# A change to a kernel

A Trainium2 kernel in raw Bass. Each change is traced through the code before it is run; then its result is given, and at the end why.

## The inputs

From the reference program:

~~~python
D_MODEL = 1024
BATCH = 1
SEQ = 256
DEPTH = 2
N_MIXERS = 2
MLA_HEADS = 8
MLA_Q_RANK = 384
MLA_KV_RANK = 256
MLA_NOPE_DIM = 128
MLA_ROPE_DIM = 64
MLA_V_DIM = 128
ROPE_THETA = 10000.0
MOBA_HEADS = 8
MOBA_HEAD_DIM = D_MODEL // MOBA_HEADS
MOBA_BLOCK = 256
MOBA_TOP_K = 3
REL_BUCKETS = 32
REL_MAX_DISTANCE = 1024
D_FF = 4 * D_MODEL
Q_BLOCK = 128
RMS_EPS = 1e-6
N_MLA_LAYERS = (DEPTH + 1) // 2
N_MOBA_LAYERS = DEPTH // 2
DEPTH_2 = 1
GRID_W = 64
CTX_LEN = 256
EPS = 1e-6
NA_HEADS = 8
HEAD_DIM = 64
NA_WIDTH = NA_HEADS * HEAD_DIM
NA_ROWS = 8
NA_COLS = 16
SSD_HEADS = 8
SSD_HEAD_DIM = 64
SSD_WIDTH = SSD_HEADS * SSD_HEAD_DIM
SSD_GROUPS = 2
SSD_STATE = 128
SSD_CONV = 3
SSD_CHUNK = 128
GN = SSD_GROUPS * SSD_STATE
XBC_WIDTH = SSD_WIDTH + 2 * GN
MIX_WIDTH = NA_WIDTH + SSD_WIDTH
IN_WIDTH = 3 * NA_WIDTH + SSD_WIDTH + XBC_WIDTH + 2 * SSD_HEADS
D_FF_2 = 2816
FFN_CONV = 3
_drawn_inputs = setup_inputs
def setup_inputs(seed=0):
    out = dict(first_inputs(seed))
    for name, value in second_inputs(seed + 1).items():
        if name != "x":
            out[name + "_2"] = value
    return out
def setup_inputs(seed=0):
    import zlib
    import numpy as np
    out = dict(_drawn_inputs(seed))
    spreads = {}
    factors = {'mla_q_a_norm': 5.154,
     'mla_kv_a_norm': 3.461,
     'mla_q_nope_norm': 5.835,
     'mla_q_rope_norm': 8.0,
     'mla_k_nope_norm': 7.248,
     'mla_k_rope_norm': 8.0,
     'moba_q_norm': 8.0,
     'moba_k_norm': 8.0,
     'ctx_2': 5.284,
     'ada_b_2': 4.563,
     'norm1_w_2': 3.671,
     'rpb_2': 8.0,
     'ssd_conv_b_2': 57.518,
     'a_log_2': 3.469,
     'ssd_d_2': 64.0,
     'ssd_norm_w_2': 5.502,
     'norm2_w_2': 3.37,
     'ffn_conv_b_2': 35.345}
    for name, (base, spread) in spreads.items():
        noise = np.random.default_rng([zlib.crc32(name.encode()), seed]).standard_normal(out[name].shape)
        drawn = base * np.exp(spread * noise) if base else spread * noise
        out[name] = __import__('jax').numpy.asarray(drawn.astype(out[name].dtype))
    for name, factor in factors.items():
        out[name] = (out[name] * factor).astype(out[name].dtype)
    return out
~~~

## The kernel

This version passes the check below. Parts that the changes do not touch are left out, as marked.

~~~python
import math
from contextlib import ExitStack
import numpy as np
import concourse.bass as bass
from concourse import mybir
F32 = mybir.dt.float32
F32R = mybir.dt.float32r
I32 = mybir.dt.int32
ALU = mybir.AluOpType
ACT = mybir.ActivationFunctionType
AX = mybir.AxisListType
P = 128
T = 256
D = 1024
KD = D // P
# ... lines 16 to 104 left out
GC, GU, RELEASED, SU = plan()
# ... lines 106 to 120 left out
DECAY = (1, 2, 4, 5, 7, 8, 10, 11)
SEGMENTS = [("G", 0), ("G", 1), ("K", 1), ("F", 0), ("G", 2), ("G", 3), ("F", 1), ("G", 4), ("G", 5), ("F", 2), ("G", 6),
# ... lines 123 to 147 left out
def repeated(ap, at, n):
    return bass.AP(ap.tensor, ap.offset + at, [list(ap.ap[0]), [0, n]])
def program(nc, weights, x_in, ctx_in, cols_in, rows_in, consts_in, pos_col_in, t5_pos_in, t5_cols_in, rpb_in, c_dram,
            final_dram, t5_dram, out):
    with ExitStack() as stack:
        def sbuf(name, shape, dt=F32):
            return stack.enter_context(nc.sbuf_tensor(name, shape, dt))
        def sem(name):
            return stack.enter_context(nc.semaphore(name))
        raw = sbuf("raw", [P, 2, SLOT])
        split = sbuf("split", [P, 2, 2, SLOT], F32R)
        acts = sbuf("acts", [P, 2, 2, 2048], F32R)
        x = sbuf("x", [P, 2, D])
        work = sbuf("work", [P, 6144])
        bias = sbuf("bias", [P, 4352])
        gates = sbuf("gates", [P, 2, D])
        arena = sbuf("arena", [P, 14336])
        cols = sbuf("cols", [P, CA[None]])
        rows = sbuf("rows", [P, RA[None]])
        consts = sbuf("consts", [P, KA[None]])
        stat = sbuf("stat", [P, 384])
        half = sbuf("half", [P, 48])
# ... lines 170 to 175 stand in the diff
        modr = sbuf("modr", [P, 64])
        ps = [stack.enter_context(nc.psum_tensor(f"bank{i}", [P, 512], F32)) for i in range(8)]
        def col(name, a=0, n=None):
            n = COLS[name] - a if n is None else n
# ... lines 180 to 183 left out
        def const(name, a=0, n=None):
            n = CONSTS[name] - a if n is None else n
            return consts[:, KA[name] + a:KA[name] + a + n]
# ... lines 187 to 195 left out
        ada_junk = view(arena, 4096, 2, D)
        c_rows = view(arena, 10240, 2, D)
        ident = const("ident")
        q0 = view(arena, 0, 2, H * 192)
        kv = view(arena, 3072, 2, H * 256)
        qnT = view(arena, 7168, H, T)
        knT = view(arena, 9216, H, T)
        qpT = view(arena, 11264, 4, T)
        kpT = view(arena, 12288, T), view(arena, 12800, T)
        kpe2 = view(arena, 12544, 2, 128)
        proj = view(arena, 7168, 2, 704)
        in_w = view(arena, 8576, KD * 384), view(arena, 8576 + KD * 384, KD * 320)
        uq_w = [view(arena, a, 3 * 512) for a in (3072, 4608, 8576)]
        cT = gates[:, :, :].rearrange("p a b -> p (a b)")[:, 0:1280]
        posb, t5d = bias[:, 3072:3520], bias[:, 3776:3808]
        qkv = view(arena, 0, 2, 3 * D)
        q1T = view(arena, 6144, H, T)
        k1T = view(arena, 8192, H, T)
        relu_t = view(arena, 0, 2, 512)
        square_t = view(arena, 1024, 2, 512)
        ctx = view(work, 0, 2, D)
        nqk = view(arena, 0, 2, 2 * NA)
        nv = view(arena, 2048, 2, NA)
        ncv = view(arena, 3072, 2, NA)
        sz = view(arena, 4096, 2, NA)
        nqT = view(arena, 5120, 4, T), view(arena, 8192, 4, T)
        nkT = view(arena, 6144, 4, 2 * T)
        BT = view(arena, 8192, 2, 2 * T)
        CT = view(arena, 9216, 2, T)
        xsr = view(arena, 9728, 2, NA)
# ... lines 226 to 232 stand in the diff
        xsT = view(work, 4096, 4, 2 * T)
        xw = view(work, 2048, 2, 2, NA)
        yrow = view(work, 4096, 2, NA)
        h0T = view(work, 5120, 2, NA)
        gact = view(arena, 1024, 2, T)
        prod_t = view(arena, 2048, 2, T)
        final = arena[:, 8192:8192 + D]
        def raw_down(d):
            at = {KF2 - 2: 6144, KF2 - 1: 7168}.get(d, 4096 + D * (d % 2))
            return arena[:, at:at + D]
# ... lines 243 to 248 left out
        t5_rows = bias[:, 0:T5N]
# ... lines 250 to 263 left out
        zeros_ready = sem("zero_rows_ready")
# ... lines 265 to 278 left out
        small_ready = sem("small_ready")
        small_free = [sem(f"small_free{i}") for i in range(4)]
# ... lines 281 to 289 left out
        ada_in = [sem(f"ada_in{i}") for i in range(2)]
        ada_used, mod_ready = sem("ada_used"), sem("modulation_ready")
        means_ready, roots_ready = sem("means_ready"), sem("roots_ready")
# ... lines 293 to 299 stand in the diff
        w_summed = sem("mask_diagonals_summed")
        w_mat, y_used, nqk_ready = sem("mask_matrix_ready"), sem("mask_matrix_used"), sem("nqk_rotated")
        glu_mid, glu_act = sem("glu_centre"), sem("glu_activated")
# ... lines 303 to 305 left out
        def sbank(u):
            return ps[4 + u % 4]
# ... lines 308 to 311 left out
        def small_out(eng, u):
            eng.wait_ge(small_ready, u + 1)
        def small_gone(eng, u):
            eng.wait_ge(small_free[u % 4], u // 4 + 1)
# ... lines 316 to 318 left out
            def step(self, ins):
                ins.then_inc(self.sem, 1)
                self.n += 1
            def settle(self):
                self.eng.wait_ge(self.sem, self.n + self.turn)
# ... lines 324 to 328 left out
        seq_c, unit_c = causal_order()
        first_w, steps_w, unit_w = grid_order()
        def window_unit(kind, i):
# ... lines 332 to 337 stand in the diff
            kind, value = RELEASED[c]
            semaphore = {"gemm": gemm_ready, "down": down_used, "small": small_ready}[kind]
            eng.wait_ge(semaphore, value if i is None else per * i + value)
# ... lines 341 to 359 left out
        def _(sp):
            sp.dma_start(x[:, :, :], x_in).then_inc(x_in_sb, 16)
            def load(name, j, i=None, pitch=0):
# ... lines 363 to 366 left out
                src = w[at] if i is None else w[pitch * i + at]
                sp.dma_start(raw[:, c % 2, 0:w.shape[2]], src).then_inc(w_loaded[c % 2], 16)
# ... lines 369 to 375 left out
            def load_mlp(name, turns, first=0):
                for j in range(first, 3):
                    load(name, j)
                if not first:
                    sp.wait_ge(small_ready, SU["att0"] + 24)
# ... lines 381 to 421 left out
            sp.dma_start(bias[:, 0:4096], rpb_in).then_inc(rpb_loaded, 16)
# ... lines 423 to 456 left out
        def _(pool):
            pool.memset(half[:, :], -0.5).then_inc(pool_step, 1)
            pool.wait_ge(pool_step, 1)
            pool.memset(bias[:, 4096:4352], 0.0).then_inc(bias_zeros, 1)
# ... lines 461 to 484 left out
            for j in (10, 11):
                ada_load(j, bias)
            roots(11, 12)
            for j in range(12, 24):
# ... lines 489 to 495 stand in the diff
            small_out(pool, SU["cb"] + 1)
            pool.memset(nqT[1][0:64], 0.0).then_inc(zeros_ready, 1)
            pool.wait_ge(zeros_ready, 3)
            for h in range(H):
                pool.wait_ge(w_mat, h + 1)
                diagonal, other = (bass.AP(Wm.tensor, Wm.offset + 768 * (h % 2) + a, [list(Wm.ap[0]), [256, 2], [1, P]])
                                   for a in (0, 384))
                pool.tensor_tensor(diagonal, diagonal, other, ALU.add).then_inc(w_summed, 1)
            roots(14, len(ROOTS))
        @block.tensor
        def _(pe):
            def small_start(u):
                if u >= 4:
                    pe.wait_ge(small_free[u % 4], u // 4)
# ... lines 510 to 520 left out
            def flip(u, pieces, large=False):
                (gemm_start if large else small_start)(u)
                for at, src in pieces:
                    k, m = src.shape[0], src.shape[1]
                    ins = pe.transpose((gbank if large else sbank)(u)[0:m, at:at + k], src, ident[0:k, 0:k])
                ins.then_inc(gemm_ready if large else small_ready, 1)
# ... lines 527 to 587 left out
            def mlp(name, norm, steps, tiles, turns, after=None, then=None):
# ... lines 589 to 596 left out
                def down(n, s, i=None):
# ... lines 598 to 600 left out
                    for half_ in range(2):
                        for t in range(2):
# ... lines 603 to 608 left out
                            if i is None and s == steps - 1:
                                ins.then_inc(small_ready, 1)
# ... lines 611 to 629 left out
            def t5_products(b):
                pe.wait_ge(t5_inds, b + 1)
                for j in range(2):
# ... lines 633 to 640 left out
                    ins.then_inc(small_ready, 1)
            def causal_attention(name, scores, value, count, beside):
                for kind, h in seq_c:
# ... lines 644 to 651 left out
                    else:
# ... lines 653 to 656 left out
                        pe.matmul(sbank(u)[:, P:T], value(1, h), pt[:, T:384], start=False, stop=True)\
                            .then_inc(small_ready, 1)
# ... lines 659 to 750 left out
            def scores0(u, h):
# ... lines 752 to 755 left out
                pe.matmul(b[:, T:384], qpT[:, h // 2, 0:P], kpT[h % 2][:, 0:P], start=False, stop=True)\
                    .then_inc(small_ready, 1)
# ... lines 758 to 804 left out
            def scores1(u, h):
                b = sbank(u)
                pe.matmul(b[:, 0:T], q1T[:, h, P:T], k1T[:, h, :], start=True, stop=True)
                pe.matmul(b[:, T:384], q1T[:, h, 0:P], k1T[:, h, 0:P], start=True, stop=True)\
                    .then_inc(small_ready, 1)
# ... lines 810 to 814 left out
            def gate_rows(g):
                u = GU["gates"] + g
                gemm_start(u)
                for m in range(4):
                    ins = pe.matmul(gbank(u)[:, P * m:P * m + P], repeated(modr[:, :], 16 + 24 * (g // 2) + 4 * (g % 2) + m, P),
                                    ident, start=True, stop=True)
# ... lines 821 to 867 left out
            for j in range(2):
# ... lines 869 to 871 left out
                if j == 0:
                    gemm_gone(pe, GU["dt"])
                    small_start(SU["dtrow"])
                    for n in range(4):
                        ins = pe.transpose(sbank(SU["dtrow"])[:, 16 * n:16 * n + 16], cum[:, P * n:P * n + P],
                                           ident[0:16, 0:16])
                    ins.then_inc(small_ready, 1)
# ... lines 879 to 884 left out
            dA = lambda t: stat[:, 160 + 16 * t:176 + 16 * t]
            def cumulative():
                pe.wait_ge(dA_ready, 1)
# ... lines 888 to 903 stand in the diff
                b = sbank(u)
                for n, (parts) in enumerate((
                        [("after", 0), ("ones", 1)], [("before", 0)], [("after", 1)], [("before", 1), ("ones", 0)])):
                    for m, (tri, t) in enumerate(parts):
                        ins = pe.matmul(b[:, 16 * n:16 * n + 16], const(tri), dA(2 + t), start=m == 0,
                                        stop=m == len(parts) - 1)
                ins.then_inc(small_ready, 1)
            def context_states():
                small_gone(pe, SU["brow"])
                pe.wait_ge(xw_ready, 4)
                for d in range(2):
# ... lines 915 to 920 left out
                    ins.then_inc(small_ready, 1)
            def state_products():
                for g in range(2):
# ... lines 924 to 928 left out
                    ins.then_inc(small_ready, 1)
# ... lines 930 to 954 left out
            def segment_start(kind, i):
                n = SEGMENTS.index((kind, i))
                if n:
                    pe.wait_ge(seg_free, n)
                else:
                    gemm_gone(pe, ku + 2)
            def grid_work(kind, i):
                if kind == "S":
                    u = window_unit(kind, i)
                    h, t = i // 2, i % 2
                    if i == 8:
                        pe.wait_ge(seg_free, SEGMENTS.index(("K", 1)) + 1)
                    small_start(u)
                    pe.matmul(sbank(u)[:, :], nqT[h % 2][:, h // 2, t * P:(t + 1) * P], nkT[:, h // 2, :],
                              start=True, stop=True).then_inc(small_ready, 1)
# ... lines 970 to 973 left out
                elif kind == "O":
                    a = 64 * (i % 2)
                    for t in range(2):
                        small_gone(pe, window_unit("P", 2 * i + t))
# ... lines 978 to 983 left out
                        val = (nv if k < 2 else ncv)[:, k % 2, i * 64:(i + 1) * 64]
                        ins = pe.matmul(pair_bank[a:a + 64, 0:T], val, pt[:, k, :], start=k == 0, stop=k == 3)
                    if i % 2:
# ... lines 987 to 996 stand in the diff
                    for at, src_ in key_pieces(i):
                        ins = pe.transpose(seg_bank[:, at:at + P], src_, ident)
                    ins.then_inc(seg_ready, 1)
                elif kind == "F":
                    t, d = i // 2, i % 2
                    segment_start(kind, i)
                    for g in range(2):
                        ins = pe.matmul(seg_bank[:, g * 256:(g + 1) * 256], CT[:, g, t * P:(t + 1) * P],
                                        h0T[:, d, g * 256:(g + 1) * 256], start=True, stop=True)
                    ins.then_inc(seg_ready, 1)
                else:
# ... lines 1008 to 1012 left out
                    for t, parts in enumerate(([(0, 0), (512, 1)], [(128, 0), (256, 1)])):
                        for m, (at, tile) in enumerate(parts):
# ... lines 1015 to 1020 left out
            for u in range(SU["nq"], SU["nq"] + 2):
                small_gone(pe, u)
            small_gone(pe, SU["nk"])
# ... lines 1024 to 1029 left out
            pe.wait_ge(zeros_ready, 3)
# ... lines 1031 to 1051 left out
            pe.wait_ge(seg_free, len(SEGMENTS))
# ... lines 1053 to 1081 left out
            def down(s, i=None):
# ... lines 1083 to 1085 left out
                for t in range(2):
                    for half_ in range(2):
# ... lines 1088 to 1090 left out
                        if i is None and s == KF2 - 1:
                            ins.then_inc(small_ready, 1)
# ... lines 1093 to 1106 left out
        def _(act):
# ... lines 1108 to 1127 left out
            def empty(u, dst, n=512, scale=None, a=0):
                gemm_out(act, u)
                src = gbank(u)[:, a:a + n]
                copy(dst, src, scale).then_inc(gemm_free[u % 4], 1)
            def small_empty(u, dst, n=512, scale=None):
                small_out(act, u)
                copy(dst, sbank(u)[:, 0:n], scale).then_inc(small_free[u % 4], 1)
# ... lines 1135 to 1138 left out
            def pair_empty(u, dst, scale=None):
                small_out(act, u)
                copy(dst, halves(u), scale).then_inc(small_free[u % 4], 1)
# ... lines 1142 to 1198 left out
            def t5_evict(b):
                for j in range(2):
                    u, at = t5_unit(b, j), 384 * (2 * b + j)
                    small_out(act, u)
                    act.activation(t5_rows[:, at:at + 384], sbank(u)[:, 0:384], ACT.Identity, bias=t5c[:, 65:66])\
                        .then_inc(small_free[u % 4], 1)
            def latents_out(u, first, count):
# ... lines 1206 to 1209 left out
                ins.then_inc(small_free[u % 4], 1)
# ... lines 1211 to 1247 left out
            copy(kpT[1][64:128], sbank(SU["kpe"])[64:128, 0:T]).then_inc(small_free[SU["kpe"] % 4], 1)
# ... lines 1249 to 1258 left out
            def causal_attention(name, count, beside):
                def probabilities(h):
                    b = h % 2
                    act.wait_ge(max_ready, count + h + 1)
                    for tile, a, n in ((1, 0, 256), (0, 256, 128)):
                        ins = act.activation(att[:, 1024 + 512 * b + a:1024 + 512 * b + a + n],
                                             att[:, 512 * b + a:512 * b + a + n], ACT.Exp,
                                             bias=stat[:, 56 + 2 * b + tile:57 + 2 * b + tile],
# ... lines 1267 to 1293 left out
            def square_relu(name, beside=None, peel=0):
                def hidden(s, i=None):
                    u = GU[name] + s
                    act.activation(relu_t[:, s % 2, :], gbank(u)[:, :], ACT.Relu).then_inc(gemm_free[u % 4], 1)
# ... lines 1298 to 1316 left out
            with act.Fori(0, 2) as i:
                for j in range(4):
                    used(c0 + j, i, 4)
                    for m in range(j - 1, j + 1) if j % 2 else ():
# ... lines 1321 to 1323 left out
                        act.activation(att[:, 512 * (m % 2):512 * (m % 2) + 512], gbank(u)[:, :], ACT.Square,
                                       scale=stat[:, m % 2:m % 2 + 1]).then_inc(sq_ready, 1)
# ... lines 1326 to 1370 left out
            def softplus():
                act.wait_ge(sp_abs, 1)
                act.activation(tmp(2), tmp(1), ACT.Exp, scale=-1.0).then_inc(sp_exp, 1)
# ... lines 1374 to 1379 stand in the diff
                    softplus()
                used(GC["xs"] + j)
                for n in (2 * j, 2 * j + 1):
                    u, y, m = conv_units[n]
                    gemm_out(act, u)
                    act.activation(y, gbank(u)[:, 0:m], ACT.Identity, scale=col("conv_w", 3 * n + 1, 1),
                                   bias=col("conv_b", n, 1)).then_inc(conv_mid, 1)
                for n in (2 * j, 2 * j + 1):
                    u, y, m = conv_units[n]
                    gemm_gone(act, u)
                    act.activation(y, y, ACT.Silu).then_inc(conv_act, 1)
# ... lines 1391 to 1397 stand in the diff
            for n, dst in enumerate((xsr[:, 0], xsr[:, 1], cxsr[:, 0], cxsr[:, 1])):
                small_empty(SU["xsrow"] + n, dst)
            used(GC["z"])
# ... lines 1401 to 1415 left out
            for n in range(2):
# ... lines 1417 to 1419 left out
                copy(pair(nqT[1], n)[64:128], halves(u)[64:128], 0.125).then_inc(small_free[u % 4], 1)
# ... lines 1421 to 1424 left out
            for i in range(2 * H + 1):
                if i < 2 * H:
                    u = window_unit("S", i)
                    act.wait_ge(max_ready, 2 * H + i + 1)
# ... lines 1429 to 1438 stand in the diff
                    pair_out(2)
                if i:
                    h, t = (i - 1) // 2, (i - 1) % 2
                    u = window_unit("P", i - 1)
                    small_out(act, u)
                    copy(view(att, 2048 + 1024 * (h % 2), 4, T)[:, :, t * P:(t + 1) * P], halves(u, 4, P))\
                        .then_inc(small_free[u % 4], 1)
                if i == 2:
                    segment_out(act, "K", 1)
                    copy(pair(nkT, 1), seg_bank[:, :].rearrange("p (a b) -> p a b", a=2)).then_inc(seg_free, 1)
# ... lines 1449 to 1476 left out
            def glu(s, i=None):
# ... lines 1478 to 1481 left out
                act.activation(gact[:, b, :], gbank(u)[:, 0:T], ACT.Identity, scale=w, bias=bb).then_inc(glu_mid, 1)
# ... lines 1483 to 1501 left out
            for t in range(2):
                for half_ in range(2):
                    n, a = 2 * half_ + t, 512 * half_
                    act.wait_ge(small_ready, SU["d2"] + 2 * t + half_ + 1)
# ... lines 1506 to 1508 left out
        def _(v):
# ... lines 1510 to 1543 left out
            def split_lo(c, i=None, pitch=0):
                v.wait_ge(hi_ready, c + 1 if i is None else pitch * i + (c + 1))
                n = chunk_width(c)
                v.tensor_tensor(split[:, c % 2, 1, 0:n], raw[:, c % 2, 0:n], split[:, c % 2, 0, 0:n].bitcast(F32),
                                ALU.subtract).then_inc(lo_ready, 1)
# ... lines 1549 to 1554 left out
            def cols_scale(name, n, gain, shift=None, large=False):
# ... lines 1556 to 1559 left out
                src = (gbank if large else sbank)(u)[:, :].rearrange("p (a b) -> p a b", a=4)
                g = spread(gain[:, k:k + 4], 1, P)
                if shift is None:
                    v.tensor_tensor(dst, src, g, ALU.mult).then_inc(free, 1)
                else:
                    step(v.tensor_tensor(dst, src, g, ALU.mult))
                    settle()
                    v.tensor_tensor(dst, dst, spread(shift[:, k:k + 4], 1, P), ALU.add).then_inc(free, 1)
            def cols_lo(name, n, which=0):
                k, t = place(name, n)
                v.wait_ge(act_hi, HI0[name] + n + 1)
                v.tensor_tensor(tokens_of(which, 1, k, t), quarters_of(n), tokens_of(which, 0, k, t).bitcast(F32),
                                ALU.subtract).then_inc(act_lo, 1)
# ... lines 1573 to 1580 left out
            def two_values(name, n, gain, shift):
# ... lines 1582 to 1590 left out
                ins.then_inc((gemm_free if large else small_free)[u % 4], 1)
# ... lines 1592 to 1597 left out
            def add_scaled(u, n):
# ... lines 1599 to 1601 left out
                v.scalar_tensor_tensor(dst, sbank(u)[:, :], stat[:, 4 + t:5 + t], dst, ALU.mult, ALU.add)\
                    .then_inc(small_free[u % 4], 1)
            def add_units(units, ns, small=False, gate=None):
                free, bank = (small_free, sbank) if small else (gemm_free, gbank)
                for n in ns:
# ... lines 1607 to 1609 left out
                    if gate is None:
                        v.tensor_tensor(dst, bank(u)[:, :], dst, ALU.add).then_inc(free[u % 4], 1)
# ... lines 1612 to 1617 left out
                if gate is not None:
                    for n in ns:
                        half, t = n // 2, n % 2
                        dst = x[:, t, 512 * half:512 * (half + 1)]
                        v.tensor_tensor(dst, dst, att[:, 512 * n:512 * (n + 1)], ALU.add).then_inc(x_added, 1)
# ... lines 1623 to 1704 left out
            v.tensor_scalar(cosines, cosines, math.pi / 2, None, ALU.add).then_inc(angles, 1)
# ... lines 1706 to 1786 left out
            def head_squares(n):
# ... lines 1788 to 1791 left out
                v.tensor_reduce(stat[:, at:at + heads_], sq, AX.X, ALU.add).then_inc(sq_used, 1)
# ... lines 1793 to 1819 left out
            def causal_attention(name, scale, bias_of, count, beside=None):
                def logits(h):
# ... lines 1822 to 1825 left out
                    v.scalar_tensor_tensor(lg, sbank(u)[:, 0:384], scale, bias_of(h), ALU.mult, ALU.add)\
                        .then_inc(small_free[u % 4], 1)
# ... lines 1828 to 1840 left out
                def head_lo(h):
                    u = SU[name] + unit_c[("O", h)]
                    v.wait_ge(out_hi, count + h + 1)
                    v.tensor_tensor(acts[:, 1, 1, h * T:(h + 1) * T], sbank(u)[:, 0:T],
                                    acts[:, 1, 0, h * T:(h + 1) * T].bitcast(F32), ALU.subtract)\
                        .then_inc(small_free[u % 4], 1)
# ... lines 1847 to 1886 left out
            def modulation():
# ... lines 1888 to 1893 left out
                v.tensor_tensor(modr[:, 40:48], modr[:, 40:48], col("ada_cols", 40, 8), ALU.add).then_inc(mod_ready, 1)
# ... lines 1895 to 1933 left out
            for i in range(2):
                for j in range(4):
                    used(GC["qkv"] + 4 * i + j)
                    for m in range(j - 1, j + 1) if j % 2 else ():
# ... lines 1938 to 1940 left out
                        v.tensor_reduce(stat[:, at:at + 4], sq, AX.X, ALU.add).then_inc(sq_used, 1)
# ... lines 1942 to 1995 left out
            z_, az, ez, uz, lz, se, mk = (tmp(k) for k in range(7))
# ... lines 1997 to 1999 left out
            v.wait_ge(zeros_ready, 1)
            v.tensor_copy(cum, gbank(u)[0:16, :]).then_inc(gemm_free[u % 4], 1)
# ... lines 2002 to 2004 left out
            def outer_taps(n):
# ... lines 2006 to 2010 left out
                src = gbank(u)[:, 0:m * T].rearrange("p (a b) -> p a b", a=m)
                step(v.scalar_tensor_tensor(y[:, :, 1:T], src[:, :, 0:T - 1], col("conv_w", 3 * n, 1), y[:, :, 1:T],
                                            ALU.mult, ALU.add))
                settle()
                v.scalar_tensor_tensor(y[:, :, 0:T - 1], src[:, :, 1:T], col("conv_w", 3 * n + 2, 1), y[:, :, 0:T - 1],
                                       ALU.mult, ALU.add).then_inc(gemm_free[u % 4], 1)
# ... lines 2017 to 2020 left out
            v.tensor_tensor(z_.rearrange("p (a b) -> p a b", a=4), sbank(u)[:, 0:64].rearrange("p (a b) -> p a b", a=4),
                            spread(row("dt_bias"), 0, 4), ALU.add).then_inc(small_free[u % 4], 1)
            small_gone(v, u)
            v.scalar_tensor_tensor(az, z_, -1.0, z_, ALU.mult, ALU.max).then_inc(sp_abs, 1)
            v.wait_ge(sp_exp, 1)
            v.tensor_scalar(uz, ez, 1.0, None, ALU.add).then_inc(sp_u, 1)
            step(v.tensor_scalar(se, ez, 1.0 / 3, -0.5, ALU.mult, ALU.add))
            step(v.tensor_scalar(mk, ez, 0.01, None, ALU.is_lt))
            settle()
            step(v.tensor_tensor(se, se, ez, ALU.mult))
            settle()
            step(v.scalar_tensor_tensor(se, se, 1.0, ez, ALU.add, ALU.mult))
            settle()
            v.wait_ge(sp_ln, 1)
# ... lines 2035 to 2042 stand in the diff
            for n in range(2, 8):
                outer_taps(n)
            grid = const("grid")
            rotated = [(GU["q"] + t, t, 0, 8) for t in range(2)] \
                + [(GU["k"] + 3 * j + t, t, NA + 256 * j, 4) for j in range(2) for t in range(2)]
            def rotate(n):
                u, t, at, heads_ = rotated[n]
                gemm_out(v, u)
                src = gbank(u)[:, 0:64 * heads_].rearrange("p (h d) -> p h d", d=64)
                tm = [view(att, 1024 * (n % 2) + 256 * k, heads_, 32) for k in range(4)]
                for k, (a, r) in enumerate(((0, 0), (1, 1), (1, 0), (0, 1))):
                    ins = v.tensor_tensor(tm[k], src[:, :, 32 * a:32 * a + 32],
# ... lines 2055 to 2062 left out
                step(v.tensor_tensor(dst[:, :, 0:32], tm[0], tm[1], ALU.subtract))
                ins = v.tensor_tensor(dst[:, :, 32:64], tm[2], tm[3], ALU.add)
                if n % 2:
                    ins.then_inc(nqk_ready, 1)
                else:
# ... lines 2068 to 2078 stand in the diff
            small_gone(v, SU["later"])
            lx = tmp(7).rearrange("p (l d h) -> p l d h", l=2, d=2)
            wl = tmp(8)[:, 0:32].rearrange("p (l d h) -> p l d h", l=2, d=2)
            dtv = dt.rearrange("p (a b) -> p a b", a=4)
# ... lines 2083 to 2085 left out
            for t in range(2):
                small_gone(v, SU["xsrow"] + 2 + t)
            for t in range(2):
                for d in range(2):
                    if (t, d) == (0, 1):
                        used(GC["z"])
                    v.tensor_tensor(xw[:, t, d, :].rearrange("p (h q) -> p h q", q=64),
                                    cxsr[:, t, :].rearrange("p (h q) -> p h q", q=64),
                                    spread(wl[:, t, d, :], 1, 64), ALU.mult).then_inc(xw_ready, 1)
            heads = lambda ap: ap.rearrange("p (h q) -> p h q", q=64)
            used(GC["z"] + 1)
            v.wait_ge(xw_ready, 4)
            for t in range(2):
                small_gone(v, SU["xsrow"] + t)
# ... lines 2100 to 2102 left out
            for g in range(2):
# ... lines 2104 to 2106 left out
                upto, since = const("upto", 0, P), const("since", P, P)
                step(v.tensor_tensor(cbm[:, g, 0:128], b[:, 0:128], upto, ALU.mult))
                step(v.tensor_copy(cbm[:, g, 128:256], b[:, 128:256]))
                step(v.tensor_tensor(cbm[:, g, 256:384], b[:, 384:512], upto, ALU.mult))
                step(v.tensor_tensor(cbm[:, g, 384:512], b[:, 0:128], since, ALU.mult))
                step(v.tensor_copy(cbm[:, g, 512:640], b[:, 256:384]))
                v.tensor_tensor(cbm[:, g, 640:768], b[:, 384:512], since, ALU.mult).then_inc(small_free[u % 4], 1)
# ... lines 2114 to 2116 left out
            def window_logits(i):
# ... lines 2118 to 2121 left out
                every = bias[:, :]
                padded = bass.AP(every.tensor, every.offset + at, [list(every.ap[0]), [4096 - at, 2], [1, T]])
                v.tensor_tensor_reduce(out=logits, in0=logits, in1=padded, scale=-1.0, scalar=3.0e38,
                                       op0=ALU.add, op1=ALU.min, accum_out=stat[:, 56 + b:57 + b]).then_inc(max_ready, 1)
            def window_normalise(i):
                b = i % 2
                small_gone(v, window_unit("S", i))
                step(v.reciprocal(stat[:, 64 + b:65 + b], stat[:, 60 + b:61 + b]))
                settle()
                pr = att[:, 1024 + 512 * b:1536 + 512 * b]
                v.tensor_scalar(pr, pr, stat[:, 64 + b:65 + b], None, ALU.mult).then_inc(probs_ready, 1)
            def pair_lo(p):
                v.wait_ge(out_hi, 2 * H + p + 1)
# ... lines 2135 to 2166 stand in the diff
                        step(ins)
            def carried_rows(n):
                t, d = n // 2, n % 2
# ... lines 2170 to 2176 stand in the diff
                settle()
                step(v.tensor_tensor(yrow[:, t, :], yrow[:, t, :], tm, ALU.add))
            def gated_rows(t):
                v.wait_ge(y_ready, t + 1)
                settle()
                v.tensor_tensor(yrow[:, t, :], y_banks[t][:, :], yrow[:, t, :], ALU.add).then_inc(y_free, 1)
# ... lines 2183 to 2200 left out
            for i in range(2 * H + 1):
                if i < 2 * H:
                    window_logits(i)
                if i:
# ... lines 2205 to 2212 stand in the diff
                    used(GC["k"] + 1)
                if i == 14:
                    gated_rows(0)
                if i == 16:
# ... lines 2217 to 2223 left out
            for n in range(2):
                u, at = window_unit("T", n), (4 + 2 * n) * T
                v.wait_ge(act_hi, HI0["yT"] + n + 1)
                for a in range(2):
                    ins = v.scalar_tensor_tensor(acts[:, 1, 1, at + a * T:at + (a + 1) * T], sbank(u)[:, a * T:(a + 1) * T],
                                                 col("ssd_norm", 2 * n + a, 1),
                                                 acts[:, 1, 0, at + a * T:at + (a + 1) * T].bitcast(F32),
                                                 ALU.mult, ALU.subtract)
                    if a == 0:
                        step(ins)
                ins.then_inc(small_free[u % 4], 1)
# ... lines 2235 to 2258 left out
            def glu(s, i=None):
                u, b, k = GU["glu"] + s, s % 2, 0 if i is None else i
                v.wait_ge(glu_mid, 4 * k + (s + 1))
                for tap in (0, 2):
                    w = cols[:, bass.ds(12 * k + (CA["fconv_w"] + 3 * s + tap), 1)]
                    y = gact[:, b, 1:T] if tap == 0 else gact[:, b, 0:T - 1]
                    src = gbank(u)[:, 0:T - 1] if tap == 0 else gbank(u)[:, 1:T]
# ... lines 2266 to 2280 left out
                v.tensor_tensor(acts[:, 1, 1, T * (s % 4):T * (s % 4) + T], prod_t[:, b, :],
                                acts[:, 1, 0, T * (s % 4):T * (s % 4) + T].bitcast(F32), ALU.subtract).then_inc(act_lo, 1)
# ... lines 2283 to 2326 left out
def constants():
    i = np.arange(P)
    upto = (i[:, None] <= i[None, :]).astype(np.float32)
# ... lines 2330 to 2348 left out
def kernel(**inputs):
# ... lines 2350 to 2360 left out
    def mlp(layer):
        parts = (chunks(g["mlp_w_in"][layer], KD, 256), chunks(g["mlp_w_out"][layer], 2, D))
# ... lines 2363 to 2456 left out
~~~

## The check

Each version is built for the chip and then run in the instruction-level simulator with its race detector on. The run must end, and the outputs must be finite and agree with the reference within bounds. A version can fail by a data race, a semaphore race, a deadlock, NaN or inf, wrong values, a read of memory that it has not written, or a refusal by the build. The simulator fills memory that was never written with NaN and refuses most reads of bytes that still belong to an earlier tile.

## Change 1, to the kernel above

~~~diff
--- before.py
+++ after.py
@@ -170,6 +170,8 @@
         posc = sbuf("posc", [P, 2], I32)
         post = sbuf("post", [P, 448], I32)
         t5c = sbuf("t5c", [P, 66])
+        cumr = sbuf("cumr", [P, 512], F32R)
+        pick = sbuf("pick", [P, 8], F32R)
         posf = sbuf("posf", [P, 2])
         rot = sbuf("rot", [P, 2, 2, 32])
         adac = sbuf("adac", [P, 80])
@@ -226,7 +228,7 @@
         cxsr = view(arena, 10752, 2, NA)
         Bcr = view(arena, 11776, 2, 2, P)
         cbm = view(arena, 12288, 2, 768)
-        cum, cum_rows = arena[0:16, 13824:14336], arena[:, 13824:14336]
+        cum = arena[0:16, 13824:14336]
         tmp = lambda k: arena[:, 12288 + 64 * k:12352 + 64 * k]
         E = (work[:, 0:768], arena[:, 0:768])
         Wm = view(arena, 10752, 2, 768)
@@ -293,7 +295,9 @@
         conv_mid, conv_act = sem("conv_centre"), sem("conv_activated")
         sp_abs, sp_exp, sp_u, sp_ln = (sem("softplus_" + n) for n in ("abs", "exp", "one_plus", "ln"))
         a_exp, dA_ready, ecum_ready = sem("a_exp"), sem("dA_ready"), sem("exp_cum")
-        xw_ready, seg_exp = sem("xw_ready"), sem("seg_exp")
+        dt_ready, dt_ln, shifts_ready = sem("dt_ready"), sem("ln_dt"), sem("decay_shifts_ready")
+        cum_parts = sem("cum_parts_ready")
+        xw_ready = sem("xw_ready")
         seg_ready, seg_free = sem("segment_ready"), sem("segment_free")
         y_ready, y_free = sem("state_rows_ready"), sem("state_rows_free")
         pair_ready, pair_free = sem("head_pair_ready"), sem("head_pair_free")
@@ -332,6 +336,7 @@
             return SU["na"] + unit_w[(kind, i)]
         seg_bank, y_banks, pair_bank = (gbank(GU["out"]), (gbank(GU["out"] + 1), gbank(GU["out"] + 2)),
                                         gbank(GU["out"] + 3))
+        parts = ((0, 256, 0, 0), (256, 384, 128, 1), (384, 512, 256, 0), (512, 768, 256, 1))
         def segment_out(eng, kind, i):
             eng.wait_ge(seg_ready, SEGMENTS.index((kind, i)) + 1)
         def released(eng, c, i=None, per=0):
@@ -489,7 +494,7 @@
                 pool.wait_ge(ada_used, j - 1)
                 ada_load(j, bias)
             roots(12, 14)
-            pool.memset(cum_rows, 0.0).then_inc(zeros_ready, 1)
+            pool.memset(cumr[:, :].bitcast(F32), 0.0).then_inc(zeros_ready, 1)
             pool.wait_ge(zeros_ready, 1)
             pool.memset(nqT[0][64:128], 0.0).then_inc(zeros_ready, 1)
             pool.wait_ge(zeros_ready, 2)
@@ -888,16 +893,17 @@
                 u = SU["cum"]
                 small_start(u)
                 b = sbank(u)
-                pe.matmul(b[0:16, 0:T], dA(0), const("upto"), start=True, stop=False)
-                pe.matmul(b[0:16, P:T], dA(1), const("upto", 0, P), start=False, stop=True)
-                pe.matmul(b[0:16, T:2 * T], dA(1), const("since"), start=True, stop=False)
-                pe.matmul(b[0:16, T:T + P], dA(0), const("since", P, P), start=False, stop=True).then_inc(small_ready, 1)
+                pe.matmul(b[0:8, 0:T], dA(0)[:, 0:8], const("upto"), start=True, stop=False)
+                pe.matmul(b[0:8, P:T], dA(1)[:, 0:8], const("upto", 0, P), start=False, stop=True)
+                pe.matmul(b[0:8, T:2 * T], dA(1)[:, 8:16], const("since"), start=True, stop=False)
+                pe.matmul(b[0:8, T:T + P], dA(0)[:, 8:16], const("since", P, P), start=False, stop=True)\
+                    .then_inc(small_ready, 1)
             def cumulative_columns():
                 small_gone(pe, SU["cum"])
                 u = SU["cumcol"]
                 small_start(u)
                 for n in range(4):
-                    ins = pe.transpose(sbank(u)[:, 16 * n:16 * n + 16], cum[:, P * n:P * n + P], ident[0:16, 0:16])
+                    ins = pe.transpose(sbank(u)[:, 8 * n:8 * n + 8], cum[0:8, P * n:P * n + P], ident[0:8, 0:8])
                 ins.then_inc(small_ready, 1)
                 u = SU["later"]
                 small_start(u)
@@ -987,10 +993,10 @@
                         ins.then_inc(pair_ready, 1)
                 elif kind == "G":
                     segment_start(kind, i)
-                    for d in range(2):
-                        ins = pe.matmul(seg_bank[:, d * T:(d + 1) * T], repeated(ident, 8 * d + i, P),
-                                        cum_rows[:, d * T:(d + 1) * T], start=True, stop=True)
-                    ins.then_inc(seg_ready, 1)
+                    if i == 0:
+                        pe.wait_ge(cum_parts, 1)
+                    pe.matmul(seg_bank[:, :], repeated(pick[:, :], i, P), cumr[:, :], start=True, stop=True)\
+                        .then_inc(seg_ready, 1)
                 elif kind == "K":
                     segment_start(kind, i)
                     pe.wait_ge(nqk_ready, 3)
@@ -1374,6 +1380,8 @@
                 act.activation(stat[:, 80:96], row("a_log"), ACT.Exp).then_inc(a_exp, 1)
                 act.wait_ge(sp_u, 1)
                 act.activation(tmp(4), tmp(3), ACT.Ln).then_inc(sp_ln, 1)
+                act.wait_ge(dt_ready, 1)
+                act.activation(tmp(9)[:, 0:32], stat[:, 96:128], ACT.Ln).then_inc(dt_ln, 1)
             used(GC["dt"])
             for j in range(4):
                 if j == 1:
@@ -1391,7 +1399,7 @@
             used(GC["q"])
             used(GC["q"] + 1)
             small_gone(act, SU["cumcol"])
-            act.activation(stat[:, 320:384], stat[:, 256:320], ACT.Exp).then_inc(ecum_ready, 1)
+            act.activation(stat[:, 320:352], stat[:, 256:288], ACT.Exp).then_inc(ecum_ready, 1)
             u = SU["later"]
             small_out(act, u)
             act.activation(tmp(7), sbank(u)[:, 0:64], ACT.Exp).then_inc(small_free[u % 4], 1)
@@ -1429,10 +1437,17 @@
                     act.activation(att[:, 1024 + 512 * (i % 2):1536 + 512 * (i % 2)], sbank(u)[:, :], ACT.Exp, scale=-1.0,
                                    bias=stat[:, 56 + i % 2:57 + i % 2], accum_out=stat[:, 60 + i % 2:61 + i % 2])\
                         .then_inc(small_free[u % 4], 1)
-                if i - 1 in DECAY:
-                    h = DECAY.index(i - 1)
-                    act.wait_ge(seg_free, SEGMENTS.index(("G", h)) + 1)
-                    act.activation(E[h % 2], E[h % 2], ACT.Exp).then_inc(seg_exp, 1)
+                if i in DECAY:
+                    h = DECAY.index(i)
+                    segment_out(act, "G", h)
+                    if h == 0:
+                        act.wait_ge(shifts_ready, 1)
+                    if h >= 2:
+                        act.wait_ge(w_mat, h - 1)
+                    for n, (a, e, src, t) in enumerate(parts):
+                        c = 288 + 8 * t + h + 16 * (n // 2)
+                        ins = act.activation(E[h % 2][:, a:e], seg_bank[:, src:src + e - a], ACT.Exp, bias=stat[:, c:c + 1])
+                    ins.then_inc(seg_free, 1)
                 if i == 1:
                     context_keys(1)
                 if i == 14:
@@ -2035,8 +2050,8 @@
             for op, b in ((ALU.subtract, lz), (ALU.mult, mk), (ALU.add, lz)):
                 step(v.tensor_tensor(se, se, b, op))
                 settle()
-            step(v.scalar_tensor_tensor(dt, z_, 0.0, se, ALU.max, ALU.add))
-            settle()
+            v.scalar_tensor_tensor(dt, z_, 0.0, se, ALU.max, ALU.add).then_inc(dt_ready, 1)
+            v.wait_ge(dt_ready, 1)
             v.wait_ge(a_exp, 1)
             v.scalar_tensor_tensor(stat[:, 160:224].rearrange("p (a b) -> p a b", a=4), dt.rearrange("p (a b) -> p a b", a=4),
                                    -1.0, spread(stat[:, 80:96], 0, 4), ALU.mult, ALU.mult).then_inc(dA_ready, 1)
@@ -2068,11 +2083,21 @@
                     step(ins)
             u = SU["cum"]
             small_out(v, u)
-            v.tensor_copy(cum, sbank(u)[0:16, :]).then_inc(small_free[u % 4], 1)
+            v.tensor_copy(cum[0:8], sbank(u)[0:8, :]).then_inc(small_free[u % 4], 1)
+            small_gone(v, u)
+            step(v.tensor_tensor(pick[:, :], ident[:, 0:8], ident[:, 32:40], ALU.add))
+            step(v.tensor_copy(cumr[0:8, :], cum[0:8]))
+            settle()
+            v.tensor_tensor(cumr[32:40, :], cum[0:8], cumr[0:8, :].bitcast(F32), ALU.subtract).then_inc(cum_parts, 1)
             used(GC["q"])
             u = SU["cumcol"]
             small_out(v, u)
-            v.tensor_copy(stat[:, 256:320], sbank(u)[:, 0:64]).then_inc(small_free[u % 4], 1)
+            v.tensor_copy(stat[:, 256:288], sbank(u)[:, 0:32]).then_inc(small_free[u % 4], 1)
+            small_gone(v, u)
+            v.wait_ge(dt_ln, 1)
+            v.tensor_tensor(stat[:, 288:320].rearrange("p (d t h) -> p d t h", d=2, t=2),
+                            tmp(9)[:, 0:32].rearrange("p (t d h) -> p d t h", t=2, d=2),
+                            stat[:, 256:288].rearrange("p (d t h) -> p d t h", d=2, t=2), ALU.subtract).then_inc(shifts_ready, 1)
             used(GC["q"] + 1)
             rotate(0)
             rotate(1)
@@ -2135,32 +2160,17 @@
                 v.tensor_tensor(acts[:, 1, 1, p * T:(p + 1) * T], pair_bank[:, 0:T],
                                 acts[:, 1, 0, p * T:(p + 1) * T].bitcast(F32), ALU.subtract)\
                     .then_inc(pair_free, 1)
-            parts = ((0, 256, 0, 0), (256, 384, 128, 1), (384, 512, 256, 0), (512, 768, 256, 1))
-            def decay(h):
-                segment_out(v, "G", h)
+            def matrix(h):
+                v.wait_ge(seg_free, SEGMENTS.index(("G", h)) + 1)
                 if h == 0:
                     for g in range(2):
                         small_gone(v, SU["cb"] + g)
-                    small_gone(v, SU["cumcol"])
-                if h >= 2:
-                    v.wait_ge(w_mat, h - 1)
-                for n, (a, e, src, t) in enumerate(parts):
-                    c = 256 + 16 * t + h if n < 2 else 256 + 32 + 16 * t + 8 + h
-                    ins = v.tensor_scalar(E[h % 2][:, a:e], seg_bank[:, src:src + e - a], stat[:, c:c + 1], 0.0,
-                                          ALU.subtract, ALU.min)
-                    if n == 3:
-                        ins.then_inc(seg_free, 1)
-                    else:
-                        step(ins)
-                settle()
-            def matrix(h):
-                v.wait_ge(seg_exp, h + 1)
                 if h >= 2:
                     v.wait_ge(y_used, h - 1)
                 for n, (a, e, src, t) in enumerate(parts):
                     c = 96 + 16 * t + h if n < 2 else 96 + 16 * t + 8 + h
                     ins = v.scalar_tensor_tensor(Wm[:, h % 2, a:e], E[h % 2][:, a:e], stat[:, c:c + 1],
-                                                 cbm[:, h // 4, a:e], ALU.mult, ALU.mult)
+                                                 cbm[:, h // 4, a:e], ALU.min, ALU.mult)
                     if n == 3:
                         ins.then_inc(w_mat, 1)
                     else:
@@ -2170,7 +2180,7 @@
                 tm = arena[:, 1024:1536]
                 v.wait_ge(ecum_ready, 1)
                 segment_out(v, "F", n)
-                c = 320 + 32 * d + 16 * t + 8 * d
+                c = 320 + 16 * d + 8 * t
                 v.tensor_tensor(heads(tm), heads(seg_bank[:, :]), spread(stat[:, c:c + 8], 1, 64), ALU.mult)\
                     .then_inc(seg_free, 1)
                 v.wait_ge(seg_free, SEGMENTS.index(("F", n)) + 1)
@@ -2205,8 +2215,6 @@
                     window_normalise(i - 1)
                 if i % 3 == 0 and 3 <= i <= 12:
                     carried_rows(i // 3 - 1)
-                if i in DECAY:
-                    decay(DECAY.index(i))
                 if i - 1 in DECAY:
                     matrix(DECAY.index(i - 1))
                 if i == 13:
~~~

### Trace

1. Hunks in order.
- Allocation: `cumr` [128,512] F32R and `pick` [128,8] F32R are new, about 2 KiB per partition.
- `cum_rows` is dropped; `cum` stays at arena 13824 on 16 partitions.
- Semaphores `dt_ready`, `dt_ln`, `shifts_ready`, `cum_parts` are added and `seg_exp` removed. `parts` moves to the outer scope.
- Pool's first `zeros_ready` memset goes to `cumr`.
- TensorE: cumulative sums take 8 rows, the column transpose is 8 wide, and G is one F32R matmul.
- ScalarE: one more Ln into `tmp(9)`, a narrower Exp, and decay read from `seg_bank` with a bias.
- VectorE: `dt_ready`, the hi/lo split of cum, the shifts, `matrix` with `min`, a new `carried_rows` column; `decay` is gone.

2. Does 8-row cum keep the directions apart? `dA` holds 16 columns, d*8+h. The first pair uses `[:, 0:8]` with `upto`, the second `[:, 8:16]` with `since`, so columns 0:256 are d=0 and 256:512 are d=1. Each direction's start matmul is followed by its partner before the other direction starts, so clearing the bank's bits loses no open partial sum. The transpose puts block n=2d+t at 8n, so a column is 16d+8t+h. `carried_rows` reads 320+16d+8t: d=1, t=1 gives 344:352, the last eight of `stat[:, 320:352]`. Indices agree.

3. Is every partition of the G operands written? Pool writes all of `cumr` through a bitcast. VectorE waits `zeros_ready` 1 before its first cum copy, hence before writing `cumr[0:8]` and `cumr[32:40]`. `pick` is written over 128 partitions from ident columns h and 32+h, so pick[p,h] is 1 at p=h and p=32+h. The matmul sums hi and lo. The steps settle before the subtract, which carries `cum_parts`; TensorE waits for 1 at G0. These operands start at partition 0 or 32, and the two SBUF inputs of the subtract both start at 0. No unwritten byte remains.

4. Did the old memset also guard the arena under `cum`? Pool still reaches the same point before raising `zeros_ready`, and `v.wait_ge(zeros_ready, 1)` still precedes the cum write. The rewrite of `cum[0:8]` follows `small_out(v, u)` for cum, issued by TensorE after its dtrow transposes. The Trainium skill says MATMULs complete in program order, so the old reads are over. `small_gone(v, u)` covers the read back. Closed.

5. Can the extra Ln deadlock softplus? ScalarE raises `sp_ln`, then waits `dt_ready`. VectorE needs `sp_ln` to form dt, raises `dt_ready`, then waits it itself and `a_exp`, raised earlier. No cycle. `stat[:, 96:128]` is t*16+d*8+h, and the view `p (t d h) -> p d t h` permutes it to the order of 288:320. `small_gone(v, u)` and `dt_ln` order both inputs. The patterns have three free dimensions.

6. Is `tmp(9)` free? It lies at 12864, and the Ln uses 12864:12896; `tmp(8)` ends at 12864. cbm (12288:13824) overlaps it, but VectorE writes cbm after `dt_ln` and after its shift read, with several settles between. Earlier occupants of the slot and other uses in left-out lines cannot be seen.

7. Is the new formula the old one? Old: exp(min(row-col,0))*dt*cbm. New: exp(row+ln dt-col), then min with dt, then times cbm. For row-col≤0 the min keeps the exponential; above 0 it keeps dt. Bias column for n=0: 288+h; n=1: 296+h; n=2: 304+h; n=3: 312+h, matching (d,t,h). Equal in exact arithmetic.

8. Can the unclamped Exp overflow? In a masked half of a diagonal block row-col is positive, a sum of up to 127 steps of dt times exp(a_log), and a_log is scaled by 3.469. It may pass 88, making E infinite. Then `ALU.min` with dt yields dt and the mask in cbm supplies zero, so no inf*0 arises. Whether the intermediate infinity itself trips the check depends on the drawn values and on how the check watches intermediates. This stays a risk.

9. Is `seg_free` still one chain? TensorE waits for n before segment n. ScalarE frees G0 at i=1, G1 and then K1 at i=2; VectorE frees F0 at i=3; ScalarE frees G2 and G3 at i=4 and 5; VectorE frees F1 at i=6. The order matches `SEGMENTS`, and no later increment can come early. `matrix(h)` waits for index+1, raised by the last of four Exp writes on the in-order ScalarE queue.

10. Reuse of E: for h≥2 ScalarE waits `w_mat` ≥ h-1. At h=2, i=4, it needs matrix(0), done by VectorE at i=2. At h=7, i=11, it needs matrix(5), at VectorE i=9. E[1] covers arena 0:768, where nqk's first rows lay; K1's second key half starts at 768, so it is spared. E[0] is work 0:768; its last earlier use is not fully printed. Shifts are ordered by `shifts_ready` at h=0.

11. Can ScalarE's new wait deadlock? At iteration i it now waits for G before copying P(i-1). A cycle would form if TensorE put, ahead of that G, an O or a small unit waiting for P(i-1)'s copy. For example, at i=2, O0 ahead of G1 would wait for P1. `grid_order` is left out, so that relation is not shown. VectorE formerly waited on G at the same i, so nothing needing VectorE's later work stands ahead of G; the ScalarE copy is newly behind it.

12. Hi/lo accuracy: `pick` holds ones and zeros, the low part is formed by subtraction from the rounded high part, and products are accumulated in fp32. Errors matter only where the decay is not vanishing.

13. Weighed: no certain fault. Open risks are an infinity in masked entries and the unprinted TensorE order. The riskiest new access is ScalarE's read of `seg_bank` with its overwrite of E, closed by `segment_out(act, "G", h)` and `act.wait_ge(w_mat, h - 1)`. A pass is the likelier forecast.

Verdict before the run: it passes the check (chance of passing: 62 in 100).

### Result

The version produced NaN or inf.

~~~text
NonfiniteError: dt.float32@bank1_set:[[512, 128], [1, 256]]_acted has 8108 nonfinite elements, 24.74365234375%
~~~

## Trying a fix

Step 8 found this as a risk. The message's `bank1`, 128 partitions by 256 columns, fits the first `parts` entry; its 8108 nonfinite elements nearly fill the 8128 masked places. The exponent must be bounded before Exp, per part, because two parts share columns 128:256 with different masks.

~~~diff
--- before.py
+++ after.py
@@ -298,5 +298,5 @@
         dt_ready, dt_ln, shifts_ready = sem("dt_ready"), sem("ln_dt"), sem("decay_shifts_ready")
         cum_parts = sem("cum_parts_ready")
-        xw_ready = sem("xw_ready")
+        xw_ready, seg_exp = sem("xw_ready"), sem("seg_exp")
         seg_ready, seg_free = sem("segment_ready"), sem("segment_free")
         y_ready, y_free = sem("state_rows_ready"), sem("state_rows_free")
@@ -1446,7 +1446,14 @@
                         act.wait_ge(w_mat, h - 1)
                     for n, (a, e, src, t) in enumerate(parts):
+                        c = 256 + 8 * t + h + 16 * (n // 2)
+                        ins = act.activation(E[h % 2][:, a:e], seg_bank[:, src:src + e - a], ACT.Relu, scale=-1.0,
+                                             bias=stat[:, c:c + 1])
+                    ins.then_inc(seg_free, 1)
+                    act.wait_ge(seg_free, SEGMENTS.index(("G", h)) + 1)
+                    for n, (a, e, src, t) in enumerate(parts):
                         c = 288 + 8 * t + h + 16 * (n // 2)
-                        ins = act.activation(E[h % 2][:, a:e], seg_bank[:, src:src + e - a], ACT.Exp, bias=stat[:, c:c + 1])
-                    ins.then_inc(seg_free, 1)
+                        ins = act.activation(E[h % 2][:, a:e], E[h % 2][:, a:e], ACT.Exp, scale=-1.0,
+                                             bias=stat[:, c:c + 1])
+                    ins.then_inc(seg_exp, 1)
                 if i == 1:
                     context_keys(1)
@@ -2096,7 +2103,6 @@
             small_gone(v, u)
             v.wait_ge(dt_ln, 1)
-            v.tensor_tensor(stat[:, 288:320].rearrange("p (d t h) -> p d t h", d=2, t=2),
-                            tmp(9)[:, 0:32].rearrange("p (t d h) -> p d t h", t=2, d=2),
-                            stat[:, 256:288].rearrange("p (d t h) -> p d t h", d=2, t=2), ALU.subtract).then_inc(shifts_ready, 1)
+            v.tensor_copy(stat[:, 288:320].rearrange("p (d t h) -> p d t h", d=2, t=2),
+                          tmp(9)[:, 0:32].rearrange("p (t d h) -> p d t h", t=2, d=2)).then_inc(shifts_ready, 1)
             used(GC["q"] + 1)
             rotate(0)
@@ -2162,5 +2168,5 @@
                     .then_inc(pair_free, 1)
             def matrix(h):
-                v.wait_ge(seg_free, SEGMENTS.index(("G", h)) + 1)
+                v.wait_ge(seg_exp, h + 1)
                 if h == 0:
                     for g in range(2):
~~~

Relu forms max(col-row, 0), so Exp sees at most ln dt and stays finite; ln dt is no longer rounded into a large cumulative sum. `seg_free` orders the Relu results before Exp, and `seg_exp` orders Exp before `matrix`. VectorE still skips the clamp. New risks are one more semaphore and the additional ScalarE pass; the F32R row sum and the unprinted segment order remain untested. A pass is likelier. Chance of passing: 77 in 100.

The patched version passed the check.

The run confirms that bounding the exponent by `ACT.Relu` before `ACT.Exp` cures the fault for the check; the patched version was not run on a chip. The patch gives up the combined shift and the single ScalarE pass, while VectorE still does without `decay`. `ALU.min` stays, now nearly idle. The new `ACT.Ln` would still give an infinity if dt were exactly zero; the drawn inputs showed none. No hunk was tested alone.

## Why change 1 failed

The check lists "NaN or inf" as a failure, and its message names the result of an activation. So the rule holds at each activation: a later `ALU.min` and the mask in `cbm` do not excuse an infinity on the way. Before the change, `decay` applied `ALU.subtract, ALU.min` with 0.0, which held the argument at or below 0 ahead of Exp. By the code's arithmetic min(inf, dt) is dt, and the mask gives zero (not run).

On a chip. Only the checker objects to this; by the code and the pages no harm to the result on a chip follows (not run).

The trace in hindsight. Step 8 named the place and the later rescue, then left it as "a risk", and step 13 forecast a pass. What decided was the check's own text, which lists "NaN or inf" beside the demand that the outputs be finite. The printed hints were the removed `0.0` with `ALU.min` ahead of Exp, which shows that positive arguments were expected, and, for the size, `'a_log_2': 3.469`, which multiplies a logarithm that is exponentiated. Step 8 thought of "up to 127 steps"; the count leaves so few masked entries finite that most direct neighbours of the diagonal overflowed too.

Step 7's "Equal in exact arithmetic" proves too little: adding ln dt to a shift beside a large col can round part of it away on the diagonal, where the weight lies. The size of that error was not run. The patched version keeps ln dt as a bias of its own, added after col - row is formed and clamped, so it does not have that rounding.

Step 11's possible deadlock did not occur in the patched version, which keeps the same `segment_out` wait.

To carry over. When a change moves a clamp from before an exponential to after it, size the exponential's argument on the entries that a mask later discards. A check that refuses infinities on the way fails there even if the final product is finite.
